# A change to a kernel

A Trainium2 kernel in Tile. Each change is traced through the code before it is run; then its result is given, and at the end why.

## The inputs

From the reference program:

~~~python
D_MODEL = 1024
BATCH = 1
SEQ = 128
DEPTH = 1
DEC_BATCH = 1
DEC_SEQ = 1024
PAST_LEN = 128
GRID_W = 64
N_DIR = 2
RWKV_HEADS = 8
RWKV_HEAD_DIM = 64
RWKV_WIDTH = RWKV_HEADS * RWKV_HEAD_DIM
DECAY_LORA = 64
ICLR_LORA = 64
GATE_LORA = 128
MLSTM_HEADS = 4
MLSTM_HEAD_DIM = 128
MLSTM_WIDTH = MLSTM_HEADS * MLSTM_HEAD_DIM
MLSTM_CHUNK = 64
D_FF = 2816
RMS_EPS = 1e-6
RWKV_GN_EPS = 64e-5
MLSTM_GN_EPS = 1e-5
DECAY_SCALE = 0.606531
RWKV_COLS = 3 * RWKV_WIDTH + N_DIR * DECAY_LORA + N_DIR * ICLR_LORA + GATE_LORA
MLSTM_COLS = 4 * MLSTM_WIDTH + 2 * N_DIR * MLSTM_HEADS
GATE_COLS = 2 * D_MODEL
IN_COLS = RWKV_COLS + MLSTM_COLS + GATE_COLS
kernel_name = 'bidir_rwkv7_mlstm_prefix_dit_step'
_first_inputs = setup_inputs
_narrow_inputs = setup_inputs
~~~

The reference program's inputs, by name, type and shape:

~~~text
x_prompt: float32 [1, 128, 1024]
x_sample: float32 [1, 1024, 1024]
c: float32 [1, 1024]
state_rwkv: float32 [1, 1, 2, 8, 64, 64]
state_mlstm_C: float32 [1, 1, 2, 4, 128, 128]
state_mlstm_n: float32 [1, 1, 2, 4, 128]
state_mlstm_m: float32 [1, 1, 2, 4]
c_ctx: float32 [1024]
ada_w: float32 [1, 1024, 6144]
ada_b: float32 [1, 6144]
norm_g: float32 [1, 4, 1024]
w_in: float32 [1, 1024, 6032]
rwkv_mu: float32 [1, 1920]
rwkv_w0: float32 [1, 2, 512]
rwkv_w_up: float32 [1, 2, 64, 512]
rwkv_a0: float32 [1, 2, 512]
rwkv_a_up: float32 [1, 2, 64, 512]
rwkv_g_up: float32 [1, 128, 512]
rwkv_kk_scale: float32 [1, 512]
rwkv_k_a: float32 [1, 512]
rwkv_r_k: float32 [1, 8, 64]
rwkv_lnx_g: float32 [1, 512]
rwkv_lnx_b: float32 [1, 512]
mlstm_conv: float32 [1, 3, 3, 1024]
mlstm_gate_b: float32 [1, 2, 2, 4]
mlstm_gn_g: float32 [1, 512]
w_branch_rwkv: float32 [1, 512, 1024]
w_branch_mlstm: float32 [1, 512, 1024]
w_out: float32 [1, 1024, 1024]
ffn_up: float32 [1, 1024, 5632]
ffn_conv: float32 [1, 3, 3, 2816]
ffn_conv_b: float32 [1, 2816]
ffn_down: float32 [1, 2816, 1024]
~~~

## The kernel

This version passes the check below. Parts that the changes do not touch are left out, as marked.

~~~python
from contextlib import ExitStack
import numpy as np
import concourse.bass as bass
import concourse.tile as tile
from concourse import mybir
F32 = mybir.dt.float32
F32R = mybir.dt.float32r
AF = mybir.ActivationFunctionType
ALU = mybir.AluOpType
PSUM = bass.MemoryType.PSUM
DRAM = bass.MemoryType.DRAM
T = 1152
NB = 9
G3 = 384
D = 1024
LC = 64
NCH = 18
DECAY = 0.606531
DFF = 2816
NFB = 22
BIG = 1.0e30
PARAM_ROWS = [
# ... lines 23 to 42 left out
def tile_kernel(tc, A, O, dbg=None, stop=None):
    with ExitStack() as ctx:
        _body(tc, ctx, A, O, dbg or {}, stop)
def _body(tc, ctx, A, O, dbg, stop):
    nc = tc.nc
    class Ordered:
        def __init__(self, eng):
            self.eng, self.on = eng, False
        def __getattr__(self, name):
            f = getattr(self.eng, name)
            return (lambda *a, **k: tc.keep_in_program_order(f(*a, **k))) if self.on else f
    v, s, gp, pe, sy = (Ordered(e) for e in (nc.vector, nc.scalar, nc.gpsimd, nc.tensor, nc.sync))
    pdma, adma, wdma = gp.dma_start, s.dma_start, s.dma_start
    def dma(*a):
        return sy.dma_start(*a)
    def pinned(it):
        for e in (v, s, gp, sy):
            e.on = True
        next(it)
        for e in (v, s, gp, sy):
            e.on = False
    dpool = ctx.enter_context(tc.tile_pool(name="dram", bufs=1, space=DRAM))
    def dram(name, shape):
        if name in dbg:
            return dbg[name]
        return dpool.tile(list(shape), F32, name=name)
    def pool(name, bufs, stack=None):
        return (stack or ctx).enter_context(tc.tile_pool(name=name, bufs=bufs))
    cst = pool("cst", 1)
    actp = pool("actp", 1)
    rings = {}
    pst = [ExitStack()]
    def banks(**kw):
        pst[0].close()
        pst[0] = ExitStack()
        for nm, n in kw.items():
            rings[nm] = pst[0].enter_context(tc.tile_pool(name=nm, bufs=n, space=PSUM))
    def psg(shape, name="pg"):
        return rings["pg"].tile(shape, F32, tag="pg", name=name)
    def pss(shape, name="ps"):
        return rings["ps"].tile(shape, F32, tag="ps", name=name)
    def psf(shape, name="pf"):
        return rings["pf"].tile(shape, F32, tag="pf", name=name)
    ctx.callback(lambda: pst[0].close())
    banks(pg=3, ps=5)
    def xrows(b):
        return A["x_prompt"][0] if b == 0 else A["x_sample"][0][128 * (b - 1):128 * b]
# ... lines 90 to 120 left out
    cr = crp.tile([128, 8, 2], F32, name="cr")
# ... lines 122 to 124 left out
    def load_x(b):
        xt = xp.tile([128, D], F32, name="xt", tag="xt", bufs=NB)
        dma(xt, xrows(b))
        xts.append(xt)
    ident = cst.tile([128, 128], F32, name="ident")
# ... lines 130 to 132 left out
    sel = cst.tile([128, 2], F32, name="sel")
# ... lines 134 to 137 left out
    eps6 = cst.tile([128, 1], F32, name="eps6")
    gp.memset(eps6, 1e-6)
    mhalf = cst.tile([128, 8], F32, name="mhalf")
    gp.memset(mhalf, -0.5)
    par = cst.tile([128, 512], F32, name="par")
# ... lines 143 to 170 left out
    load_params(0, 1, pdma, prow.tile([128, 128], F32, name="prow"))
    prow2 = prow.tile([128, 384], F32, name="prow2")
    def P(nm, i=0, n=1):
        return par[:, off[nm] + i:off[nm] + i + n]
    ones = cst.tile([128, 128], F32, name="ones")
    gp.memset(ones, 1.0)
    blk = cst.tile([128, 128], F32, name="blk")
# ... lines 178 to 180 left out
    msk = cst.tile([128, 2, 128], F32, name="msk")
# ... lines 182 to 190 left out
    AS = [actp.tile([128, 2, 8, G3], F32R, name=f"act{g}") for g in range(3)]
    modT = cst.tile([128, 48, 2], F32, name="modT")
    sc = cst.tile([128, 8, 32], F32, name="sc")
# ... lines 194 to 196 left out
    def mod_cols(c0, n, parts, aw_, rowpool, ps_):
# ... lines 198 to 208 left out
        row = rowpool.tile([128, n], F32, name="mrow", tag="mrow", bufs=1)
# ... lines 210 to 219 left out
    def ng(i):
        return P("norm_g", 8 * i, 8).unsqueeze(2).to_broadcast([128, 8, 2])
    def make_scale(name, blk0, i, plus):
        t_ = cst.tile([128, 8, 2], F32, name=name)
        v.scalar_tensor_tensor(t_, modT[:, blk0:blk0 + 8, :], plus, ng(i), op0=ALU.add, op1=ALU.mult)
        return t_
    def rows_out(i, src):
        for c in range(2):
            dma(grd[i, c].rearrange("(k p) -> p k", p=128), src[:, :, c])
    def rows_in(i, tiles):
        for c, t_ in enumerate(tiles):
            dma(t_, grd[i, c:c + 1, :].to_broadcast([128, D]))
        return tiles
    sc1 = cst.tile([128, 8, 2], F32, name="sc1")
    sh1 = modT[:, 0:8, :]
    wa2 = A["ada_w"][0][:, 0:2 * D].rearrange("(p k) (a n) -> p k a n", k=8, a=2)
    def mods1(f):
        aw = awp.tile([128, 8, 2, 128], F32, name="aw")
        dma(aw, wa2[:, :, :, 128 * f:128 * f + 128])
        pm = pss([128, 256], "pmod")
        for k in range(8):
            j = 32 * (k % 4)
            pe.matmul(pm[j:j + 32], sc[:, k, :], aw[:, k].rearrange("p a n -> p (a n)"), start=(k < 4),
                      stop=(k >= 4), tile_position=(0, j))
        row = crp.tile([128, 256], F32, name="mrow", tag="mrow", bufs=3)
        s.activation(row, pm, AF.Copy)
        return row
    def mods1b(f, row):
        pt = pss([128, 2, 2], "pmt")
        for j in range(2):
            pe.matmul(pt[:, j, :], row[:, 128 * j:128 * j + 128], sel, start=True, stop=True)
        v.tensor_tensor(modT[:, f:f + 9:8, :], pt, par[:, off["ada_b"] + f:off["ada_b"] + f + 9:8].unsqueeze(2)
                        .to_broadcast([128, 2, 2]), op=ALU.add)
        v.scalar_tensor_tensor(sc1[:, f, :], modT[:, 8 + f, :], 1.0, P("norm_g", f).to_broadcast([128, 2]),
                               op0=ALU.add, op1=ALU.mult)
    def rstd_of(src, dst, eps, n):
        s.activation(dst, src, AF.Sqrt, bias=eps[:src.shape[0]], scale=1.0 / n)
        v.reciprocal(dst, dst)
    ssx = crp.tile([128, NB], F32, name="ssx")
    def norm_x(g):
        g3 = slice(3 * g, 3 * g + 3)
        for b in range(3 * g, 3 * g + 3):
            sq = xp.tile([128, D], F32, name="sq", tag="sq", bufs=2)
            if g == 1:
                v.scalar_tensor_tensor(sq, xts[b], 1.0, xts[b], op0=ALU.mult, op1=ALU.mult,
                                       accum_out=ssx[:, b:b + 1])
            else:
                s.activation(sq, xts[b], AF.Square, accum_out=ssx[:, b:b + 1])
        rstd_of(ssx[:, g3], ssx[:, g3], eps6, D)
        for b in range(3 * g, 3 * g + 3):
            v.tensor_scalar(xts[b], xts[b], ssx[:, b:b + 1], None, op0=ALU.mult)
    def mod_x(g, fs=range(8)):
        for f in fs:
# ... lines 273 to 276 left out
            hf = xp.tile([128, 3, 128], F32, name="hf0", tag="hf0", bufs=4)
# ... lines 278 to 292 left out
    def stage():
        return zst[0].tile([128, T], F32, name="zraw", tag="zraw")
    nsplit = [0]
    def split_w(srcs, nk, ncol, pool_=None, tag="w", bufs=2):
        raw = wp.tile([128, nk, ncol], F32, name="wraw", tag="wlo", bufs=4)
# ... lines 298 to 301 left out
        if pool_ is None:
            hi = wp.tile([128, nk, ncol], F32R, name="whi", tag="whi", bufs=2)
            lo = wp.tile([128, nk, ncol], F32R, name="wlo", tag="wlo", bufs=4)
        else:
            hi = pool_.tile([128, nk, ncol], F32R, name="whi", tag=tag + "hi", bufs=bufs)
            lo = pool_.tile([128, nk, ncol], F32R, name="wlo", tag=tag + "lo", bufs=bufs)
# ... lines 308 to 310 left out
    def kp(src):
        return src.rearrange("(k p) n -> p k n", p=128)
    PARTS = ((0, 0), (0, 1), (1, 0))
    def mm_split(out, wt, at, nk):
        i, last = 0, 3 * nk - 1
        for (hw, ha) in PARTS:
            for k in range(nk):
                pe.matmul(out, wt(hw, k), at(ha, k), start=(i == 0), stop=(i == last))
                i += 1
    def gemm_part(w2, g, evac, ncol=128, nk=8, ps_=None):
        pt = (ps_ or psg)([128, G3])
        mm_split(pt[:ncol], lambda h, k: w2[h][:, k, :], lambda h, k: AS[g][:, h, k, :], nk)
        evac(g, pt)
    def gemm_block(src, evac, nk=8, ncol=128, ps_=None):
        w2 = split_w([kp(src)], nk, ncol)
        for g in range(3):
            gemm_part(w2, g, evac, ncol, nk, ps_)
    w_in = A["w_in"][0]
    WL = cst.tile([128, NCH, 2, 4], F32, name="WL")
    hmu = cst.tile([128, 15], F32, name="hmu")
    omu = cst.tile([128, 15], F32, name="omu")
    v.tensor_scalar(hmu, P("rwkv_mu", 0, 15), 0.5, None, op0=ALU.mult)
    v.tensor_scalar(omu, P("rwkv_mu", 0, 15), -1.0, 1.0, op0=ALU.mult, op1=ALU.add)
    oka = cst.tile([128, 4], F32, name="oka")
    SEG = ((0, 128), (128, T))
    def zr_evac(i, raw, dst):
        def evac(g, pt):
            s.activation(raw[:, G3 * g:G3 * g + G3], pt, AF.Copy)
            s.activation(dst[:, G3 * g:G3 * g + G3], pt, AF.Identity, scale=omu[:, i:i + 1])
        return evac
    def zr_shift(i, raw, dst):
        for a, b in SEG:
            v.scalar_tensor_tensor(dst[:, a + 1:b], raw[:, a:b - 1], hmu[:, i:i + 1], dst[:, a + 1:b],
                                   op0=ALU.mult, op1=ALU.add)
            v.scalar_tensor_tensor(dst[:, a:b - 1], raw[:, a + 1:b], hmu[:, i:i + 1], dst[:, a:b - 1],
                                   op0=ALU.mult, op1=ALU.add)
    def zr_block(i, dst):
        raw = stage()
        gemm_block(w_in[:, 128 * i:128 * i + 128], zr_evac(i, raw, dst))
        zr_shift(i, raw, dst)
# ... lines 351 to 353 left out
    rws = [xp.tile([128, T], F32, name=f"raw{i}") for i in (12, 13)]
# ... lines 355 to 378 left out
        for (w2, _), pt in zip(first, pts):
# ... lines 380 to 382 left out
    for (_, ev), pt in zip(first, pts):
# ... lines 384 to 403 left out
    rst = pp.tile([128, 6, LC], F32, name="rst")
    gp.memset(rst, 1.0)
    gp.memset(rst[:, :, 0:1], 0.0)
    def stack(x, name):
        xs = []
        for d in range(2):
            r, q = slice(64 * d, 64 * d + 64), slice(64 - 64 * d, 128 - 64 * d)
            xd = pp.tile([128, T], F32R, name=f"{name}{d}")
            s.activation(xd[r], x[r], AF.Copy)
            v.tensor_tensor(xd[q], x[r], xd[r].bitcast(F32), op=ALU.subtract)
            xs.append(xd)
        return xs
# ... lines 416 to 423 left out
    def solve(r, d, e, spare=None):
        NI = 96
        q = slice(NI * r, NI * r + NI)
        edma = pdma if e is gp else dma
        Lf = sp.tile([NI, 1024], F32, name="La", tag="L", bufs=3)
        Xf = sp.tile([NI, 1024], F32, name="Lb", tag="L", bufs=3) if spare is None else spare[:NI, :1024]
        edma(Lf, Ad[d, q])
        L = Lf.rearrange("n (j i) -> n j i", i=32)
        X = Xf.rearrange("n (i c) -> n i c", c=32)
        e.memset(Xf, 0.0)
        e.memset(Xf[:, 0:1024:33], 1.0)
        tmp = sp.tile([NI, 256], F32, name="tmp", tag="tmp", bufs=2)
# ... lines 436 to 446 left out
    def zg(f, ps_=None):
        sg = stage()
        def evac(g, pt):
            s.activation(sg[:, G3 * g:G3 * g + G3], pt, AF.Tanh, scale=0.5)
        gemm_block(w_in[:, 3984 + 128 * f:4112 + 128 * f], evac, ps_=ps_)
        adma(sgz[f], sg)
    def zm_gates(_):
        gt = stage()
        gb = pp.tile([16, 1], F32, name="gb")
        dma(gb, A["mlstm_gate_b"].rearrange("l a d h -> (l a d h)").unsqueeze(1))
        def evac(g, pt):
            s.activation(gt[:16, G3 * g:G3 * g + G3], pt[:16], AF.Identity, bias=gb)
        gemm_block(w_in[:, 3968:3984], evac, ncol=16)
        adma(gtd, gt[:16])
    def zm_o(f):
        so = stage()
        def evac(g, pt):
            s.activation(so[:, G3 * g:G3 * g + G3], pt, AF.Sigmoid)
        gemm_block(w_in[:, 3456 + 128 * f:3584 + 128 * f], evac)
        adma(sod[:, :, f, :].rearrange("b p t -> p b t"), so.rearrange("p (b t) -> p b t", t=128))
    def zm_v(f):
        vf = stage()
        def evac(g, pt):
            s.activation(vf[:, G3 * g:G3 * g + G3], pt, AF.Copy)
# ... lines 471 to 479 left out
    def zm_qk(f):
        raw = stage()
        acc = qap.tile([128, T], F32, name="qacc")
        def evac(g, pt):
            s.activation(raw[:, G3 * g:G3 * g + G3], pt, AF.Copy)
            s.activation(acc[:, G3 * g:G3 * g + G3], pt, AF.Copy, scale=P("mlstm_conv", 8 * 4 + f))
        gemm_block(w_in[:, 1920 + 128 * f:2048 + 128 * f], evac)
        for _ in conv_taps(v, raw, acc, lambda t: P("mlstm_conv", 8 * t + f)):
            pass
        s.activation(acc, acc, AF.Silu)
        adma(qkd[:, :, f, :].rearrange("b p t -> p b t"), acc.rearrange("p (b t) -> p b t", t=128))
    def wl_pos(d, g):
        if d == 0:
            return [(slice(6 * g, 6 * g + 6), slice(0, 6), None)]
        if g == 0:
            return [(slice(0, 2), slice(0, 2), -1), (slice(14, 18), slice(2, 6), -1)]
        return [(slice(14 - 6 * g + 0, 20 - 6 * g), slice(0, 6), -1)]
    FILL = [[(zm_o, 0), (zm_qk, 0), (zm_gates, 0), (zm_qk, 1)],
# ... lines 498 to 501 left out
    for p in range(4):
        pc = slice(128 * p, 128 * p + 128)
        wraw = stage()[:, 0:512]
        wup = [pp.tile([128, 4, 128], F32R, name=f"wup{i}", tag=f"wup{i}") for i in range(2)]
# ... lines 506 to 512 left out
        kt = pp.tile([128, T], F32, name="kt", tag="kt")
        zr_block(4 + p, kt)
        rt = pp.tile([128, T], F32, name="rt", tag="rt")
        zr_block(p, rt)
        vt = pp.tile([128, T], F32, name="vt", tag="vt")
        zr_block(8 + p, vt)
        kk = pp.tile([128, T], F32, name="kk", tag="kk")
        sq = pp.tile([128, T], F32, name="sqk", tag="zmisc")
# ... lines 521 to 529 left out
        kds = pp.tile([128, T], F32, name="kds", tag="kds")
        rf = rst.rearrange("p c t -> p (c t)")
        for d in range(2):
            Am = pp.tile([128, NCH, LC], F32, name="Am", tag="zmisc")
            cs_ = pp.tile([128, T], F32, name="cs", tag="cs")
            at_ = pp.tile([128, T], F32, name="at", tag="at")
# ... lines 536 to 545 left out
            for g in range(3):
# ... lines 547 to 555 left out
                KR = tp.tile([128, 6, 2, LC], F32, name="KR", tag="KR")
                BK = tp.tile([128, 6, 2, LC], F32, name="BK", tag="BK")
# ... lines 558 to 594 left out
            if p == 3 and d == 1:
                solve(2, d, v, pp.tile([128, T], F32, name="Lb", tag="kk"))
            elif p > 0:
                solve(p - 1, d, gp)
            if d == 0:
                fill = iter(FILL[p])
                fn, f = next(fill)
                fn(f)
        vst = pp.tile([128, NB, 128], F32, name="vst", tag="zmisc")
# ... lines 604 to 625 left out
        def load(f):
            w2s[f] = split_w([kp(w_in[:, 3984 + 128 * f:4112 + 128 * f])], 8, 128)
# ... lines 628 to 644 left out
    def fill(n):
        for _ in range(n):
            next(zq, None)
    banks(pg=2, ps=3, pf=3)
    zsc.close()
# ... lines 650 to 652 left out
    ysum = yhp.tile([128, NCH, 4, 64], F32, name="ysum", tag="yh")
    mk = pool("mk", 1, mpc)
    gT = [mk.tile([128, 128], F32, name=f"gT{i}") for i in range(3)]
    decb = mk.tile([128, 72], F32, name="decb")
# ... lines 657 to 659 left out
    TTs = [[ysp.tile([128, 4, 2, LC], F32, name=f"TT{d}{i}") for i in range(2)] for d in range(2)]
    ABs = [[ysp.tile([128, 4, 2, LC], F32, name=f"AB{d}{i}") for i in range(2)] for d in range(2)]
# ... lines 662 to 668 left out
    ORDER = [(0, 1), (1, 0)] + [(2 + i, 17 - i) for i in range(16)]
    HP = [(p, h, slice(64 * h, 64 * h + 64)) for p in range(4) for h in range(2)]
    def new_suv(n):
        suv = cp.tile([128, 2, 2, 2, 4, LC], F32, name="suv", tag="suv", bufs=2)
        for d in range(2):
            c = ORDER[n][d]
            for h in range(2):
                r = slice(64, 128) if h == 0 else slice(0, 64)
                src = Vd[h, c * LC:c * LC + LC].rearrange("t p n -> t (p n)")
                pdma(suv[r, d, h].rearrange("t x p n -> t x (p n)"),
                     src.unsqueeze(1).to_broadcast([64, 2, 4 * LC]))
        return suv
    def state_load():
        st = rp.tile([128, 2, 4, 64], F32, name="st0", tag="yt")
        for d in range(2):
            dma(st[:, d], A["state_rwkv"][0, 0, d].rearrange("(p h) i j -> (h i) p j", h=2))
        return st
    def init_state(st, suv):
        if st is None:
            for h in range(2):
                gp.memset(suv[64 * h:64 * h + 64, :, h, 0], 0.0)
            return
        pt = pss([128, 2, 4, 64], "pst")
        for d in range(2):
            for p, h, hr in HP:
                pe.matmul(pt[hr, d, p, :], st[hr, d, p, :], ident[hr, hr], start=True, stop=True)
        for h in range(2):
            hr = slice(64 * h, 64 * h + 64)
            v.tensor_copy(suv[hr, :, h, 0], pt[hr])
    class Front:
        pass
    def loads(n, d):
        c = ORDER[n][d]
        q = Front()
        q.KA = cp.tile([128, 4, 2, 128], F32, name="KA", tag="KA", bufs=4)
# ... lines 704 to 706 left out
        q.BK = cp.tile([128, 4, 128], F32, name="BKs", tag="BKs")
# ... lines 708 to 710 left out
        q.XN = cp.tile([128, 4, 32], F32, name="XN", tag="XN", bufs=4)
# ... lines 712 to 720 left out
    def scores(n, d, q):
# ... lines 722 to 729 left out
        q.A0 = cp.tile([128, 4, 32], F32, name="A0", tag="A0")
# ... lines 731 to 739 left out
        q.BT = cp.tile([128, 4, 128], F32, name="BT", tag="BT", bufs=3)
        s.activation(q.BT, pt, AF.Copy)
    def merge(qs):
        HT = cp.tile([128, 4, 32], F32, name="HT", tag="HT")
# ... lines 744 to 764 left out
    def back(n, qs, suv, suv_next, parts):
# ... lines 766 to 769 left out
        Pm = cp.tile([128, 2, 4, LC], F32, name="Pm", tag="Pm", bufs=1)
        s.activation(Pm, pt, AF.Copy, scale=-1.0)
        next(parts)
        pt = pss([128, 2, 4, LC], "pU")
        for d, q in enumerate(qs):
# ... lines 775 to 777 left out
        s.activation(suv[64:128, :, 1, 1], pt[64:128], AF.Copy)
        next(parts)
        pn = pss([128, 2, 4, LC], "pN")
        for d, q in enumerate(qs):
# ... lines 782 to 784 left out
        sn = cp.tile([128, 2, 4, LC], F32, name="sn", tag="sn2", bufs=1)
# ... lines 786 to 790 left out
        py = pss([128, 2, 4, LC], "pY")
# ... lines 792 to 795 left out
        for d in range(2):
# ... lines 797 to 800 left out
            else:
                v.tensor_tensor(ysum[:, c], py[:, d], ysum[:, c], op=ALU.add)
        next(parts)
        return sn
    def finish_ctx(sn):
        pt = pss([128, 2, 4, 64], "pfs")
        for d in range(2):
            for p, h, hr in HP:
                pe.matmul(pt[hr, d, p, :], sn[hr, d, p, :], ident[hr, hr], start=True, stop=True)
        so = rp.tile([128, 2, 4, 64], F32, name="so", tag="yt")
        v.tensor_copy(so, pt)
        for d in range(2):
            dma(O["s_rwkv"][0, 0, d].rearrange("(p h) i j -> (h i) p j", h=2), so[:, d])
    gup = rp.tile([128, 512], F32, name="gup", bufs=1)
    dma(gup, A["rwkv_g_up"][0])
    def rpost(b):
        bs = slice(128 * b, 128 * b + 128)
        y = ysum[:, 2 * b:2 * b + 2].rearrange("t c p n -> t (c p) n")
        sgd = rp.tile([128, 128], F32, name="sgd2", tag="sgd2", bufs=2)
        dma(sgd, sgdd[:, bs])
        mu = rp.tile([128, 8], F32, name="ymu", tag="ymu", bufs=2)
# ... lines 822 to 824 left out
        sq = rp.tile([128, 8, 64], F32, name="sqy", tag="bon")
        s.activation(sq, y, AF.Square)
        va = rp.tile([128, 8], F32, name="yva", tag="yva", bufs=2)
# ... lines 828 to 832 left out
        bon = rp.tile([128, 4, 128], F32, name="bon", tag="bon")
# ... lines 834 to 846 left out
        yt = rp.tile([128, 4, 128], F32, name="yt", tag="yt")
# ... lines 848 to 854 left out
    def gates():
        gi = mg.tile([128, 128], F32, name="gi")
        gf = mg.tile([128, 128], F32, name="gf")
        gp.memset(gi, 0.0)
        gp.memset(gf, 0.0)
        for d in range(2):
            for t_, o in ((gi, 0), (gf, 8)):
                dma(t_[64 * d:64 * d + 36], gtd[o + 4 * d:o + 4 * d + 4].rearrange("h (c t) -> (h c) t", t=128))
        yield
        bb = mg.tile([128, 128], F32, name="bb")
# ... lines 865 to 870 left out
        GG = mg.tile([128, 128], F32, name="GG")
        bG = mg.tile([128, 2], F32, name="bG")
# ... lines 873 to 884 left out
        for d in range(2):
            rr = mg.tile([4, NB, 2], F32, name=f"rr{d}")
            dma(rr, red[d].rearrange("(h c) x -> h c x", c=NB))
            rrs.append(rr)
            m0 = mg.tile([4, 1], F32, name=f"m0{d}")
# ... lines 890 to 892 left out
        for d, (rr, m0) in enumerate(zip(rrs, m0s)):
            mm = mg.tile([4, NB + 2], F32, name=f"mm{d}")
            mpv = mg.tile([4, NB], F32, name=f"mpv{d}")
# ... lines 896 to 907 left out
        mc = mg.tile([128, 1], F32, name="mc")
# ... lines 909 to 912 left out
        mx = mg.tile([128, 1], F32, name="mx")
# ... lines 914 to 919 left out
        LSC = -0.5 * float(np.log(128.0))
        mcs = mg.tile([128, 1], F32, name="mcs")
# ... lines 922 to 924 left out
        dc = mg.tile([128, 1], F32, name="dc")
# ... lines 926 to 932 left out
        yield
        for i, (t_, o) in enumerate(zip((gg, em, gg), gT)):
            pt = psf([128, 128], "pgt")
            pe.transpose(pt, t_, ident)
            if i == 0:
                v.tensor_scalar(o, pt, LSC, None, op0=ALU.add)
# ... lines 939 to 944 left out
    def between(n):
# ... lines 946 to 956 left out
        m = merge(qs)
        next(m)
        if due:
            due.pop(0)()
        fill(2)
        next(m)
        yield
    POST = {1: 0, 11: 4, 12: 5, 13: 3, 14: 6, 15: 2, 16: 7}
# ... lines 965 to 969 left out
    for _ in merge(fr[0]):
        pass
    suv = new_suv(0)
    init_state(None, suv)
    gate, due = gates(), []
    pe.on = True
    for n in range(len(ORDER)):
# ... lines 977 to 985 left out
        if n in POST:
            r = rpost(POST[n])
            next(r)
            due.append(lambda r=r: next(r))
        if n in (3, 4, 5, 6, 8, 10):
            pinned(gate)
# ... lines 992 to 997 left out
    mbig = mf.tile([128, 2, 128], F32, name="mbig", bufs=1)
# ... lines 999 to 1007 left out
    h0 = mp.tile([128, 4, 128], F32, name="h0", tag="h0", bufs=1)
    hsum = []
    seen, Ss = set(), {}
    def hs_of(c):
        if c == 0:
            return h0
        if not hsum:
            hsum.append(yhp.tile([128, NB - 1, 4, 128], F32, name="hsum", tag="yh"))
        return hsum[0][:, c - 1]
    def pair(name):
        return pss([128, 2, 512], name)[:, :, 0:260].rearrange("p q (j n) -> p q j n", n=130)
    def cols(t_, d, c):
        return t_[:, 64 * d:64 * d + 36].rearrange("p (h c) -> p h c", c=NB)[:, :, c]
    class Chunk:
        pass
    def mload(d, c):
        q = Chunk()
        q.d, q.c, q.vx = d, c, None
        q.qk = mp.tile([128, 8, 128], F32, name="qk", tag="qk", bufs=3)
        dma(q.qk, qkd[c])
        q.MI = mp.tile([128, 2, 4, 128], F32, name="MI", tag="MI", bufs=4)
        for x in range(2):
            src = Mrd[x, d].rearrange("(h c) t -> h c t", c=NB)[:, c, :]
            dma(q.MI[:, x], src.unsqueeze(0).to_broadcast([128, 4, 128]))
        return q
    def values(q, dma_):
        q.vx = mp.tile([128, 4, 130], F32, name="vx", tag="vx", bufs=2)
        dma_(q.vx[:, :, 0:128], vmd[q.c])
        gp.memset(q.vx[:, :, 128:129], 1.0)
    def mfront(q):
# ... lines 1038 to 1044 left out
        if c not in Ss:
# ... lines 1046 to 1048 left out
            Ss[c] = mp.tile([128, 4, 128], F32, name="S", tag="S", bufs=8)
# ... lines 1050 to 1053 left out
        q.kw = mp.tile([128, 4, 128], F32, name="kw", tag="kw", bufs=2)
# ... lines 1055 to 1058 left out
    def mback(q, CN):
        d, c = q.d, q.c
        CN2 = mp.tile([128, 4, 130], F32, name="CN", tag=f"CN{d}")
# ... lines 1062 to 1072 left out
        den = mp.tile([128, 2, 2], F32, name="den", tag="den")
# ... lines 1074 to 1091 left out
    def mfinish(c):
        h3 = hs_of(c)
        mu = mf.tile([128, 4], F32, name="mu", tag="mu")
        v.tensor_reduce(mu, h3, axis=mybir.AxisListType.X, op=ALU.add)
        v.tensor_scalar(mu, mu, -1.0 / 128, None, op0=ALU.mult)
        sq = mf.tile([128, 4, 128], F32, name="sqm", tag="sqm")
        va = mf.tile([128, 4], F32, name="va", tag="va")
# ... lines 1099 to 1104 left out
        so = mf.tile([128, 4, 128], F32, name="som", tag="sqm")
# ... lines 1106 to 1115 left out
    def state(d, cn=None, nr=None):
        CN = mp.tile([128, 4, 130], F32, name="CN", tag=f"CN{d}")
# ... lines 1118 to 1128 left out
    def state_loads(d):
        cn = mf.tile([128, 4, 128], F32, name="cn0", tag="sqm")
        adma(cn, A["state_mlstm_C"][0, 0, d].rearrange("h v k -> v h k"))
        nr = mf.tile([4, 128], F32, name="nr0", tag="nr0")
        adma(nr, A["state_mlstm_n"][0, 0, d])
        return cn, nr
    def state_out(d, CN):
        pt = psf([128, 4, 128], "pmo")
        for h in range(4):
            pe.transpose(pt[:, h, :], CN[:, h, 0:128], ident)
        co = mf.tile([128, 4, 128], F32, name="co", tag="sqm")
        v.tensor_copy(co, pt)
        dma(O["s_C"][0, 0, d].rearrange("h v k -> v h k"), co)
        pt = psf([4, 128], "pmo2")
        pe.transpose(pt, CN[:, :, 128], ident)
        no = mf.tile([4, 128], F32, name="no", tag="nr0")
        v.tensor_copy(no, pt)
        dma(O["s_n"][0, 0, d], no)
    MORD = [(0, 0)] + [(1 + i, 8 - i) for i in range(8)]
    SEQ = [(d, cc[d]) for cc in MORD for d in range(2)]
# ... lines 1149 to 1153 left out
    rps = [rpost(b) for b in (1, 8)]
    next(rps[0])
    for q in qs[0:2]:
        mfront(q)
    next(rps[1])
    fill(2)
    fins, half = [], []
    for i, (d, c) in enumerate(SEQ):
# ... lines 1162 to 1165 left out
        if i < 2:
            next(rps[i])
            sts[d] = state(d, *sts[d])
        for m in half:
            next(m)
        half = fins[0:1]
        del fins[0:1]
        for m in half:
            next(m)
        if i + 2 < len(SEQ):
            mfront(qs[i + 2])
# ... lines 1177 to 1183 left out
    for m in half:
        next(m)
    for m in fins:
        next(m)
        fill(2)
        next(m)
    pe.on = False
    if stop == "ym":
# ... lines 1192 to 1196 left out
    with tc.tile_pool(name="br", bufs=1) as bp, tc.tile_pool(name="brl", bufs=2) as bl:
        ys = [bp.tile([128, 2, 4, T], F32R, name="y2" + nm) for nm in "mr"][::-1]
        def load_y(y2, src, dma_):
            for k in range(4):
                dma_(y2[:, 1, k].bitcast(F32), src[k])
                s.activation(y2[:, 0, k], y2[:, 1, k].bitcast(F32), AF.Copy)
                v.tensor_tensor(y2[:, 1, k], y2[:, 1, k].bitcast(F32), y2[:, 0, k].bitcast(F32), op=ALU.subtract)
# ... lines 1204 to 1209 left out
        for f in range(8):
# ... lines 1211 to 1213 left out
            for i in range(2):
                t_ = bl.tile([128, T], F32, name=f"sg{i}", tag="sg", bufs=3)
                dma(t_, sgz[8 * i + f])
                sgs.append(t_)
            for g in range(3):
                gs = slice(G3 * g, G3 * g + G3)
                for i in range(2):
# ... lines 1221 to 1223 left out
                    if i == 0 and g < 2:
                        next(mods)
                m = sgs[0][:, gs]
                gp.tensor_tensor(m, m, sgs[1][:, gs], op=ALU.add)
# ... lines 1228 to 1244 left out
    TH = 288
    X = {}
    def quarter(t_, i):
        return t_[:, 4 * TH * i:4 * TH * i + 4 * TH].rearrange("p (k t) -> p k t", t=TH)
    def f32(ap):
        return ap.bitcast(F32)
    def x_load(c, q, t, dst):
        o = 2 * TH * c + TH * t
        dma(f32(dst), h2d[q][:, :, o:o + TH])
    def x_split(c, nm, raw, hi, lo):
        s.activation(hi, f32(raw), AF.Copy)
        v.tensor_tensor(lo, f32(raw), f32(hi), op=ALU.subtract)
        X[nm, c] = (hi, lo)
    def x_tmp():
        return xap.tile([128, T], F32, name="xs", tag="ua").rearrange("p (k t) -> p k t", t=TH)
    def x_sub(e, out, a, b):
        e.tensor_tensor(out, f32(a), f32(b), op=ALU.subtract)
        return out
    def modulate(xh, b):
        c = 0 if b == 0 else 1
        for q in range(2):
            pt = (pss if b < NB - 1 else psg)([128, 4, 128], "ptx")
            for j in range(4):
                f = 4 * q + j
                pe.transpose(pt[:, j, :], xh[:, 128 * f:128 * f + 128], ident)
            if q == 0 or b == NB - 1:
                hf = wt.tile([128, 4, 128], F32, name="hf", tag="hf", bufs=1)
            else:
                hf = wp.tile([128, 8, 128], F32, name="hf", tag="whi", bufs=2)[:, 0:4]
            for j in range(4):
                f = 4 * q + j
                if j % 2:
                    s.activation(hf[:, j, :], pt[:, j, :], AF.Identity, scale=sc2[:, f, c:c + 1],
                                 bias=sh2[:, f, c:c + 1])
                else:
                    v.tensor_scalar(hf[:, j, :], pt[:, j, :], sc2[:, f, c:c + 1], sh2[:, f, c:c + 1],
                                    op0=ALU.mult, op1=ALU.add)
            dma(h2d[q][:, :, 128 * b:128 * b + 128], hf)
    with tc.tile_pool(name="wo", bufs=1) as wop:
        gr = rows_in(0, [wop.tile([128, D], F32, name=f"grow{c}") for c in range(2)])
        wo2 = [split_w([A["w_out"][0][128 * k:128 * k + 128].unsqueeze(1)], 1, D, wop, f"wo{k}", 1) for k in range(8)]
        def wo_mm(pts, blocks):
            for k in range(8):
                for b in blocks:
                    g, o = divmod(b, 3)
                    for q in range(2):
                        for i, (ha, hw) in enumerate(((0, 0), (0, 1), (1, 0))):
                            pe.matmul(pts[b][q], AS[g][:, ha, k, 128 * o:128 * o + 128],
                                      wo2[k][hw][:, 0, 512 * q:512 * q + 512], start=(k == 0 and i == 0),
                                      stop=(k == 7 and i == 2))
        aw_ = lambda: wp.tile([128, D], F32, name="aw", tag="wlo", bufs=4)
        for blocks in ((0, 1),) + tuple((b,) for b in range(2, NB)):
            pts = {b: [psg([128, 512], "pwo") for q in range(2)] for b in blocks}
            wo_mm(pts, blocks)
            for b in blocks:
                c = 0 if b == 0 else 1
                ob = wt.tile([128, D], F32, name="ob", tag="wox")
                xt = wt.tile([128, D], F32, name="xt2", tag="xt2")
                dma(xt, xrows(b))
                ss = wt.tile([128, 2], F32, name="sso", tag="sso")
                for q in range(2):
                    pt = pts[b][q]
                    s.activation(ob[:, 512 * q:512 * q + 512], pt, AF.Square, accum_out=ss[:, q:q + 1])
                    v.tensor_tensor(ob[:, 512 * q:512 * q + 512], pt, gr[c][:, 512 * q:512 * q + 512], op=ALU.mult)
                rs = wt.tile([128, 1], F32, name="rso", tag="rso")
                v.tensor_tensor(rs, ss[:, 0:1], ss[:, 1:2], op=ALU.add)
                rstd_of(rs, rs, eps6, D)
                v.scalar_tensor_tensor(xt, ob, rs, xt, op0=ALU.mult, op1=ALU.add)
                dma(x1d[b], xt)
                s2 = wt.tile([128, 1], F32, name="s2o", tag="s2o")
                s.activation(ob, xt, AF.Square, accum_out=s2)
                rstd_of(s2, s2, eps6, D)
                v.tensor_scalar(ob, xt, s2, None, op0=ALU.mult)
                if b < NB - 1:
                    modulate(ob, b)
                    for _ in mod_cols(128 * (40 + b), 128, (8,), aw_, wt, pss):
                        pass
            if b == 5:
                x0 = actp.tile([128, 6144], F32R, name="x0", tag="act0")
                x1 = actp.tile([128, 6144], F32R, name="x1", tag="act1")
                r11, r12, r21, r22, x22l = (quarter(x0, i) for i in range(5))
                x11h, x11l, x21h, x21l, x22h = (quarter(x1, i) for i in range(5))
                for q, t, r in ((0, 0, r11), (1, 0, r21), (0, 1, r12), (1, 1, r22)):
                    x_load(0, q, t, r)
                x_split(0, "X11", r11, x11h, x11l)
                x_split(0, "X21", r21, x21h, x21l)
                x_split(0, "X22", r22, x22h, x22l)
                ta = x_sub(gp, x_tmp(), r12, r11)
                tb = x_sub(gp, x_tmp(), r22, ta)
        rows_out(1, make_scale("g2", 40, 3, 0.0))
    if stop == "h2":
        return
    up, down = A["ffn_up"][0], A["ffn_down"][0]
    banks(pg=8)
    fx = pool("fx", 1, fst)
    x2 = actp.tile([128, 6144], F32R, name="x2", tag="act2")
    xb = [quarter(x2, 4)] + [quarter(fx.tile([128, 4 * TH], F32R, name=f"xb{i}"), 0) for i in range(13)]
    def x_rest(c, ta, tb, raw, his):
        r11, r12, r21, r22 = raw
        x_split(c, "T1", ta, his[0], r11)
        tc_ = x_sub(v, x_tmp(), r22, r12)
        x_split(c, "T2", tb, his[1], r22)
        td = x_sub(v, tb, tb, r21)
        x_split(c, "T3", tc_, his[2], r12)
        x_split(c, "T4", td, his[3], r21)
    q11, q12, q21, q22 = xb[4:8]
    def x_mid():
        x_load(1, 0, 0, q11)
        x_load(1, 1, 0, q21)
        x_split(1, "X11", q11, xb[1], xb[2])
        x_split(1, "X21", q21, xb[3], xb[8])
        x_rest(0, ta, tb, (r11, r12, r21, r22), [quarter(x2, i) for i in range(4)])
    def x_late():
        x_load(1, 0, 1, q12)
        x_load(1, 1, 1, q22)
        x_split(1, "X22", q22, xb[9], xb[10])
        ta = x_sub(v, x_tmp(), q12, q11)
        tb = x_sub(v, x_tmp(), q22, ta)
        x_rest(1, ta, tb, (q11, q12, q21, q22), [xb[0]] + xb[11:14])
    PROD = ("P1", "P2", "P6", "P7", "P4", "P5", "P3")
    XOP = dict(P1="X11", P2="X21", P6="T2", P7="T3", P4="T4", P5="T1", P3="X22")
    units = [(i, m, c) for c in range(2) for i in range(2) for m in ("P1", "P2")]
    units += [(0, m, 0) for m in PROD[2:]] + [(1, "P6", 0)] + [(0, m, 1) for m in PROD[2:]] + [(1, "P6", 1)]
    units += [(1, m, c) for m in PROD[3:] for c in range(2)]
    units += [(i, m, c) for i in range(2, NFB) for m in PROD for c in range(2)]
    LATE = (1, 5, 9, 13, 17, 21)
    KO = [i for i in range(NFB) if i not in LATE] + list(LATE)
    order, last_of, first_of = [], {}, {}
    for n, (i, m, c) in enumerate(units):
        if (i, m) not in first_of:
            first_of[i, m] = n
            order.append((i, m))
        last_of[i, m] = n
    raws, HLs, s1s, nloaded, nhl = {}, {}, {}, [0], [0]
    def w_load():
        i = nloaded[0]
        nloaded[0] += 1
        ra, rv = (wp.tile([128, 8, 128], F32, name="wraw", tag="wlo", bufs=4) for _ in range(2))
        dma(ra, kp(up[:, 128 * i:128 * i + 128]))
        dma(rv, kp(up[:, DFF + 128 * i:DFF + 128 * i + 128]))
        raws[i] = (ra[:, 0:4], ra[:, 4:8], rv[:, 0:4], rv[:, 4:8])
    def hl():
        n = nhl[0]
        nhl[0] += 1
        p_, tag = ((wp, "whi"), (wt, "wox"), (wt, "xt2"))[n % 3]
        t_ = p_.tile([128, 1024], F32R, name="hl", tag=tag, bufs=2)
        return t_.rearrange("p (x k n) -> p x k n", x=2, k=4)
    def w_split(i, m):
        a11, a12, a21, a22 = raws[i]
        if m == "P6":
            s1s[i] = wt.tile([128, 4, 128], F32, name="s1", tag="hf", bufs=1)
            gp.tensor_tensor(s1s[i], a21, a22, op=ALU.add)
            gp.tensor_tensor(a21, a11, a21, op=ALU.subtract)
            v.tensor_tensor(a11, s1s[i], a11, op=ALU.subtract)
            v.tensor_tensor(a12, a12, a11, op=ALU.subtract)
        s1 = s1s.get(i)
        src = dict(P1=a11, P2=a12, P6=a11, P7=a21, P4=a22, P5=s1, P3=a12)[m]
        w = hl()
        s.activation(w[:, 0], src, AF.Copy)
        v.tensor_tensor(w[:, 1], src, f32(w[:, 0]), op=ALU.subtract)
        HLs[i, m] = w
    def conv_of(i, raw, val, ua):
        s.activation(ua, raw, AF.Identity, scale=P("ffn_conv", 22 * 4 + i), bias=P("ffn_conv_b", i))
        yield
        for _ in conv_taps(v, raw, ua, lambda t: P("ffn_conv", 22 * t + i)):
            yield
        s.activation(ua, ua, AF.Silu)
        gp.tensor_tensor(val, val, ua, op=ALU.mult)
        pdma(f2d[KO.index(i)], val)
        yield
    with tc.tile_pool(name="cv", bufs=2) as cv:
        def cvt(name):
            return (xap if name == "ua" else cv).tile([128, T], F32, name=name, tag=name)
        acts, vals = {}, {}
        def unit(i, m, c):
            w, x = HLs[i, m], X[XOP[m], c]
            t1 = slice(2 * TH * c, 2 * TH * c + TH)
            t2 = slice(2 * TH * c + TH, 2 * TH * c + 2 * TH)
            pt = psg([128, TH], "pu")
            n = 0
            for hw, hx in PARTS:
                for k in range(4):
                    pe.matmul(pt, w[:, hw, k], x[hx][:, k], start=(n == 0), stop=(n == 11))
                    n += 1
            if m == "P1" and c == 0:
                acts[i] = cvt("uraw")
            if m == "P7" and c == 0:
                vals[i] = cvt("uval")
            act, val = acts[i], vals.get(i)
            if m == "P1":
                s.activation(act[:, t2], pt, AF.Copy)
            elif m == "P2":
                v.tensor_tensor(act[:, t1], pt, act[:, t2], op=ALU.add)
            elif m == "P6":
                v.tensor_tensor(act[:, t2], pt, act[:, t2], op=ALU.add)
            elif m == "P7":
                v.tensor_tensor(val[:, t2], pt, act[:, t2], op=ALU.add)
            elif m == "P4":
                v.tensor_tensor(val[:, t1], val[:, t2], pt, op=ALU.subtract)
            elif m == "P5":
                v.tensor_tensor(val[:, t2], pt, val[:, t2], op=ALU.add)
                v.tensor_tensor(act[:, t2], pt, act[:, t2], op=ALU.add)
            else:
                v.tensor_tensor(act[:, t2], pt, act[:, t2], op=ALU.add)
        def conv(i):
            yield from conv_of(i, acts.pop(i), vals.pop(i), cvt("ua"))
        def put_off(i):
            dma(latd[LATE.index(i), 0], acts.pop(i))
            dma(latd[LATE.index(i), 1], vals.pop(i))
            yield
        SWEEPS = ((0, 4), (4, 3), (7, 2))
        NS = 15
        fgs = {}
        def f_group(sw, j):
            n = min(6, NFB - 6 * j)
            b0, nb = SWEEPS[sw]
            t_ = actp.tile([128, 2, 6, 512], F32R, name="fg", tag=f"act{(1, 0, 2, 1)[j]}")
            ts = slice(128 * b0, 128 * b0 + 128 * nb)
            for o in range(0, n, 2):
                hi, lo = (t_[:, x, o:o + 2, 0:128 * nb] for x in range(2))
                dma(f32(lo), f2d[6 * j + o:6 * j + o + 2, :, ts].rearrange("k p t -> p k t"))
                s.activation(hi, f32(lo), AF.Copy)
                v.tensor_tensor(lo, f32(lo), f32(hi), op=ALU.subtract)
                yield
            fgs[sw, j] = t_
        def wd_split(k, hi=None, lo=None):
            raw = wp.tile([128, D], F32, name="wraw", tag="wlo", bufs=4)
            dma(raw, down[128 * KO[k]:128 * KO[k] + 128])
            if hi is None:
                hi = wp.tile([128, D], F32R, name="whi", tag="whi", bufs=2)
                lo = wp.tile([128, D], F32R, name="wlo", tag="wlo", bufs=4)
            s.activation(hi, raw, AF.Copy)
            v.tensor_tensor(lo, raw, f32(hi), op=ALU.subtract)
            return hi, lo
        pe.on = True
        conving, ns, wds = None, 0, {}
        w_load()
        w_load()
        for u, (i, m, c) in enumerate(units):
            if u == 4:
                modulate(ob, NB - 1)
                x_mid()
            while ns < len(order) and (ns < 4 if u < 4 else first_of[order[ns]] <= u + 9) and \
                    (ns < 6 or last_of[order[ns - 6]] < u):
                w_split(*order[ns])
                ns += 1
                j = nloaded[0]
                if j < NFB and all((j - 2, p_) in HLs for p_ in PROD):
                    w_load()
            if u == 8:
                x_late()
            unit(i, m, c)
            if conving:
                next(conving, None)
            if (m, c) == ("P3", 1):
                if conving:
                    for _ in conving:
                        pass
                conving = (put_off if i in LATE else conv)(i)
            if i == NFB - 1 and c == 1 and m == "P6":
                g0 = f_group(0, 0)
                next(g0)
            if i == NFB - 1 and c == 1 and m == "P4":
                wds[0] = wd_split(0)
        for _ in conving:
            pass
        wds[1] = wd_split(1)
        for _ in g0:
            pass
    fst.close()
    banks(pg=8)
    with tc.tile_pool(name="fd", bufs=1) as fd, tc.tile_pool(name="fo", bufs=2) as fo:
        gr = rows_in(1, [fd.tile([128, D], F32, name=f"grow{c}") for c in range(2)])
        res = {}
        def late_convs():
            for j, i in enumerate(LATE):
                raw, val = (fo.tile([128, T], F32, name=nm, tag=nm) for nm in ("lraw", "lval"))
                dma(raw, latd[j, 0])
                dma(val, latd[j, 1])
                yield from conv_of(i, raw, val, fd.tile([128, T], F32, name="lua", tag="lua"))
        late = late_convs()
        def out_half(b, q, pt, ob, ss):
            qs = slice(512 * q, 512 * q + 512)
            s.activation(ob[:, qs], pt, AF.Square, accum_out=ss[:, q:q + 1])
            v.tensor_tensor(ob[:, qs], pt, gr[min(b, 1)][:, qs], op=ALU.mult)
        def out_norm(b, x, ob, ss):
            out = O["y_prompt"][0] if b == 0 else O["y_sample"][0][128 * (b - 1):128 * b]
            rs = ss[:, 2:3]
            s.activation(rs, ss[:, 1:2], AF.Sqrt, bias=ss[:, 0:1], scale=1.0 / D)
            v.reciprocal(rs, rs)
            for q in range(2):
                qs = slice(512 * q, 512 * q + 512)
                v.scalar_tensor_tensor(x[:, qs], ob[:, qs], rs, x[:, qs], op0=ALU.mult, op1=ALU.add)
                (dma, adma)[q](out[:, qs], x[:, qs])
        def down_mm(pt, sw, k, o, q, w, first, last):
            j, kk = divmod(k, 6)
            f = fgs[sw, j]
            for i, (hw, hf) in enumerate(PARTS):
                pe.matmul(pt, f[:, hf, kk, 128 * o:128 * o + 128], w[hw][:, 512 * q:512 * q + 512],
                          start=(first and i == 0), stop=(last and i == 2))
        def w_next(sw, k):
            if k < NS:
                wds[k] = wd_split(k)
            elif sw == 0:
                res[k] = wd_split(k, *(fd.tile([128, D], F32R, name=f"wr{x}{k}") for x in range(2)))
        for sw, (b0, nb) in enumerate(SWEEPS):
            pd = [[psg([128, 512], "pfd") for q in range(2)] for o in range(nb)]
            no = NFB - 3 if sw == 0 else NS
            for k in range(no):
                if k in (2, 7, 13):
                    for _ in f_group(sw, (k + 4) // 5):
                        pass
                if k + 2 < NFB:
                    w_next(sw, k + 2)
                w = wds.pop(k) if k < NS else res[k]
                for o in range(nb):
                    for q in range(2):
                        down_mm(pd[o][q], sw, k, o, q, w, k == 0, False)
                for _ in range(5):
                    next(late, None)
            if sw == 0:
                w_next(sw, NFB - 1)
            for o in range(nb):
                b = b0 + o
                if o == nb - 2 and sw < 2:
                    for k in range(2):
                        w_next(sw + 1, k)
                x = fo.tile([128, D], F32, name="x", tag="x")
                dma(x, x1d[b])
                ob = fo.tile([128, D], F32, name="ob", tag="ob")
                ss = fo.tile([128, 3], F32, name="sso", tag="sso")
                for q in range(2):
                    for k in range(no, NFB):
                        down_mm(pd[o][q], sw, k, o, q, res[k], False, k + 1 == NFB)
                    out_half(b, q, pd[o][q], ob, ss)
                    if q == 0:
                        v.tensor_scalar(ss[:, 0:1], ss[:, 0:1], 1.0 / D, 1e-6, op0=ALU.mult, op1=ALU.add)
                out_norm(b, x, ob, ss)
            if sw < 2:
                for _ in f_group(sw + 1, 0):
                    pass
        pe.on = False
_INS = ['x_prompt', 'x_sample', 'c', 'state_rwkv', 'state_mlstm_C', 'state_mlstm_n', 'state_mlstm_m', 'c_ctx',
        'ada_w', 'ada_b', 'norm_g', 'w_in', 'rwkv_mu', 'rwkv_w0', 'rwkv_w_up', 'rwkv_a0', 'rwkv_a_up',
        'rwkv_g_up', 'rwkv_kk_scale', 'rwkv_k_a', 'rwkv_r_k', 'rwkv_lnx_g', 'rwkv_lnx_b', 'mlstm_conv',
        'mlstm_gate_b', 'mlstm_gn_g', 'w_branch_rwkv', 'w_branch_mlstm', 'w_out', 'ffn_up', 'ffn_conv',
        'ffn_conv_b', 'ffn_down']
_OUTS = [("y_prompt", (1, 128, 1024)), ("y_sample", (1, 1024, 1024)), ("s_rwkv", (1, 1, 2, 8, 64, 64)),
         ("s_C", (1, 1, 2, 4, 128, 128)), ("s_n", (1, 1, 2, 4, 128)), ("s_m", (1, 1, 2, 4))]
def kernel(**inputs):
    import concourse.bacc as bacc
    from concourse.bass_utils import run_bass_kernel_spmd
    nc = bacc.Bacc("TRN2", target_bir_lowering=False, num_devices=1)
    arrays, A = {}, {}
    for name in _INS:
        a = np.ascontiguousarray(inputs[name])
        arrays[f"in_{name}"] = a
        A[name] = nc.dram_tensor(f"in_{name}", a.shape, mybir.dt.from_np(a.dtype), kind="ExternalInput").ap()
    O = {n: nc.dram_tensor(n, sh, F32, kind="ExternalOutput").ap() for n, sh in _OUTS}
    with tile.TileContext(nc) as tc:
        tile_kernel(tc, A, O)
    r = run_bass_kernel_spmd(nc, [arrays], core_ids=[0])
    return tuple(r.results[0][n] for n, _ in _OUTS)
~~~

## The check

Each version is built for the chip and then run in the instruction-level simulator with its race detector on. The run must end, and the outputs must be finite and agree with the reference within bounds. A version can fail by a data race, a semaphore race, a deadlock, NaN or inf, wrong values, a read of memory that it has not written, or a refusal by the build. The simulator fills memory that was never written with NaN and refuses most reads of bytes that still belong to an earlier tile. Tile gives a tile its slot at its first write; tiles of one tag take their slots in the order in which the code first writes them, while other ready work may be reordered; a deadlock over slots is found when the kernel is built.

## Change 1, to the kernel above

~~~diff
--- before.py
+++ after.py
@@ -1458,15 +1458,15 @@
         def f_group(sw, j):
             n = min(6, NFB - 6 * j)
             b0, nb = SWEEPS[sw]
-            t_ = actp.tile([128, 2, 6, 512], F32R, name="fg", tag=f"act{(1, 0, 2, 1)[j]}")
+            t_ = actp.tile([128, 2, 6, 512], F32R, name="fg", tag=f"act{(1, 0, 2)[(4 * sw + j) % 3]}")
             ts = slice(128 * b0, 128 * b0 + 128 * nb)
+            fgs[sw, j] = t_
             for o in range(0, n, 2):
                 hi, lo = (t_[:, x, o:o + 2, 0:128 * nb] for x in range(2))
                 dma(f32(lo), f2d[6 * j + o:6 * j + o + 2, :, ts].rearrange("k p t -> p k t"))
                 s.activation(hi, f32(lo), AF.Copy)
                 v.tensor_tensor(lo, f32(lo), f32(hi), op=ALU.subtract)
                 yield
-            fgs[sw, j] = t_
         def wd_split(k, hi=None, lo=None):
             raw = wp.tile([128, D], F32, name="wraw", tag="wlo", bufs=4)
             dma(raw, down[128 * KO[k]:128 * KO[k] + 128])
@@ -1551,22 +1551,31 @@
             pd = [[psg([128, 512], "pfd") for q in range(2)] for o in range(nb)]
             no = NFB - 3 if sw == 0 else NS
             for k in range(no):
-                if k in (2, 7, 13):
+                if k in (2, 7):
                     for _ in f_group(sw, (k + 4) // 5):
                         pass
+                if k == 13:
+                    g3 = f_group(sw, 3)
+                    next(g3)
+                if k == no - 1:
+                    next(g3)
                 if k + 2 < NFB:
                     w_next(sw, k + 2)
                 w = wds.pop(k) if k < NS else res[k]
                 for o in range(nb):
                     for q in range(2):
                         down_mm(pd[o][q], sw, k, o, q, w, k == 0, False)
-                for _ in range(5):
+                for _ in range(3 + k % 2):
                     next(late, None)
+            for _ in late:
+                pass
             if sw == 0:
                 w_next(sw, NFB - 1)
             for o in range(nb):
                 b = b0 + o
                 if o == nb - 2 and sw < 2:
+                    for _ in f_group(sw + 1, 0):
+                        pass
                     for k in range(2):
                         w_next(sw + 1, k)
                 x = fo.tile([128, D], F32, name="x", tag="x")
@@ -1580,9 +1589,6 @@
                     if q == 0:
                         v.tensor_scalar(ss[:, 0:1], ss[:, 0:1], 1.0 / D, 1e-6, op0=ALU.mult, op1=ALU.add)
                 out_norm(b, x, ob, ss)
-            if sw < 2:
-                for _ in f_group(sw + 1, 0):
-                    pass
         pe.on = False
 _INS = ['x_prompt', 'x_sample', 'c', 'state_rwkv', 'state_mlstm_C', 'state_mlstm_n', 'state_mlstm_m', 'c_ctx',
         'ada_w', 'ada_b', 'norm_g', 'w_in', 'rwkv_mu', 'rwkv_w0', 'rwkv_w_up', 'rwkv_a0', 'rwkv_a_up',
~~~

### Trace

Step 1. The hunks, in order.
- `f_group` tag: `(1, 0, 2, 1)[j]` becomes `(1, 0, 2)[(4 * sw + j) % 3]`. This touches the slots act0, act1 and act2 of `actp` (bufs=1).
- `fgs[sw, j] = t_` moves from the generator's end to before its loop.
- The k loop calls full groups only at k = 2 and 7. Group 3 is opened at k = 13 with one `next(g3)`, and a second `next(g3)` comes at k = no-1.
- `late` advances by `3 + k % 2` per k instead of 5, and is drained by `for _ in late` after the loop.
- `f_group(sw + 1, 0)` moves from after the tail loop to `o == nb - 2`, ahead of the two `w_next(sw + 1, k)` calls.
- The old block at the end of the sweep is removed.

Step 2. The tags by hand. Sweep 0: j=0..3 has indices 0,1,2,3, giving act1, act0, act2, act1, as before. Sweep 1: indices 4,5,6,7 mod 3 = 1,2,0,1 give act0, act2, act1, act0. Sweep 2: indices 8,9,10,11 mod 3 = 2,0,1,2 give act2, act1, act0, act2. The sequence is 1,0,2 repeated, so each group takes the slot of the group three before it. The shape [128,2,6,512] is unchanged, 24576 bytes per partition, as is x0's 6144 × 4. No growth.

Step 3. Does any group take a slot whose old holder still has readers later in program order? That would form a cycle where such a reader is queued behind a matmul that reads the new group, since `pe.on` keeps TensorE in order.
- (0,3) takes act1 at k=13 from (0,0), whose readers are k=0..5. They are issued earlier.
- (1,0) takes act0 in sweep 0's tail at o=2, from (0,1), read at k=6..11 of the main loop. The tail reads k=19..21 only, which is group 3 on act1. No conflict.
- (1,1) at k=2 takes act2 from (0,2), read at k=12..17. With no=19, those reads are in sweep 0's main loop.
- (1,2) at k=7 takes act1 from (0,3), whose last reads are sweep 0's tails, all issued.
- (1,3) at k=13 takes act0 from (1,0), read at k=0..5.
- (2,0) in sweep 1's tail at o=1 takes act2 from (1,1), k=6..11. The remaining tails read k=15..21, groups 2 and 3 on act1 and act0. Not act2.
- (2,1) takes act1 from (1,2) and (2,2) takes act0 from (1,3), both after sweep 1's tails. (2,3) takes act2 from (2,0) at k=13.

Every holder listed here has its last reader written before the newcomer's first write.

Step 4. Is every pair written before its matmul reads it, now that `fgs` is set early? Group 3 has n = min(6, 22-18) = 4, so o = 0 and 2: two yields. The first `next(g3)` at k=13 loads kk 0,1 (k=18,19); the second loads kk 2,3 (k=20,21). For sweep 0, no-1 = 18: the second next precedes the k=18 matmul, which reads kk=0 from the first pair; the tails read 19..21. For sweeps 1 and 2, no-1 = 14: the second next is at k=14 and the tails read k=15..21. Groups 1 and 2 are run to the end at k=2 and 7, before their first readers k=6 and 12. Group 0 of sweep 0 is advanced once, then finished by `for _ in g0`, before sweep 0. All bytes of columns 0..128*nb are written under the tile that `down_mm` looks up.

Step 5. Do the f2d rows exist when the groups load them? KO puts 16 ordinary blocks at rows 0..15 and LATE at rows 16..21. Rows 16 and 17 are read by group 2 at k=7, rows 18 and 19 by group 3's first pair, rows 20 and 21 by its second. The slower pace makes this the main question. Let Y be the number of nexts for one `conv_of`; its `pdma(f2d...)` runs within the Yth. The tap generator's lines are left out, so Y is not printed directly.

The old version is stated to pass. It read rows 18..21 at k=13 after 13 × 5 = 65 nexts, and all six late rows were then necessarily written, or never-written DRAM would have been read. So 6Y ≤ 65, hence Y ≤ 10.

Step 6. New counts against that bound.
- Before k=7: 3+4+3+4+3+4+3 = 24 nexts; two convolutions need at most 20.
- Before k=13: 13 × 3 + 6 = 45; four need at most 40.
- Before k=18: 18 × 3 + 9 = 63; six need at most 60.

Each read follows its write in program order, so Tile adds the RAW wait on the f2d tile. The later drain finds nothing left, or harmlessly finishes it. In sweeps 1 and 2 `late` is exhausted; `next(late, None)` returns None and the drain is empty.

Step 7. Could the plain `next(g3)` raise StopIteration? The generator has two yields and two calls in every sweep: k=13 and k=18, then 13 and 14 twice. Neither reaches the end.

Step 8. Neighbours of the moved group. On SyncE its loads come before the load of `x`; on ScalarE and VectorE its splits come before `out_half`. They wait on sweep main-loop matmuls k ≤ 11, never on the tail matmuls or on output work issued later. For sw=0, (1,0) reads rows 0..5, finished long before. The two `w_next` calls keep their order in tags whi (bufs 2) and wlo (bufs 4), and their earlier holders are wds entries popped by k=14. PSUM rings `pd` are not altered, and 4 × 2 = 8 banks remain the maximum. No circular wait forms.

Step 9. Late convolution tiles: lraw and lval rotate over two buffers, lua over one. Their order is the same and only their pacing moves. `latd` was written by `put_off` before, the last one drained by `for _ in conving`. The operands remain fp32 on the same engines. A f32 copy rounded to F32R and its subtraction are the same instructions, so values do not change.

Step 10. Removed block: its group loads are now earlier, and Tile's waits follow the tiles. Is the first group of the next sweep present before k=0 of that sweep? For sw=0, o=2 is reached as nb=4; for sw=1, o=1 as nb=3. Each occurs exactly once.

Step 11. Weighing. No fault has been met. The riskiest access is the load of f2d rows 20 and 21 at k=18 under the slower convolution pace, closed by `for _ in range(3 + k % 2)` giving 63 nexts against at most 60. Next is act0's reuse inside sweep 0's tail, closed by the mod-3 rotation. The forecast is that the version passes.

Verdict before the run: it passes the check (chance of passing: 94 in 100).

### Result

The version passed the check. It also gave the right result on a Trainium2 chip.

## Why change 1 passed

A near version produced NaN or inf:

~~~text
NonfiniteError: f2d_91 has 131072 nan elements, 100%
~~~

From that version to this one:

~~~diff
--- before.py
+++ after.py
@@ -1461,4 +1461,5 @@
             t_ = actp.tile([128, 2, 6, 512], F32R, name="fg", tag=f"act{(1, 0, 2)[(4 * sw + j) % 3]}")
             ts = slice(128 * b0, 128 * b0 + 128 * nb)
+            fgs[sw, j] = t_
             for o in range(0, n, 2):
                 hi, lo = (t_[:, x, o:o + 2, 0:128 * nb] for x in range(2))
@@ -1467,5 +1468,4 @@
                 v.tensor_tensor(lo, f32(lo), f32(hi), op=ALU.subtract)
                 yield
-            fgs[sw, j] = t_
         def wd_split(k, hi=None, lo=None):
             raw = wp.tile([128, D], F32, name="wraw", tag="wlo", bufs=4)
@@ -1552,7 +1552,12 @@
             no = NFB - 3 if sw == 0 else NS
             for k in range(no):
-                if k in (2, 7, 13):
+                if k in (2, 7):
                     for _ in f_group(sw, (k + 4) // 5):
                         pass
+                if k == 13:
+                    g3 = f_group(sw, 3)
+                    next(g3)
+                if k == no - 1:
+                    next(g3)
                 if k + 2 < NFB:
                     w_next(sw, k + 2)
~~~

The tightest place is the read of `f2d` rows 20 and 21. Those rows are written by the fifth and sixth deferred convolutions, through `pdma(f2d[KO.index(i)], val)`, and these now advance by only `3 + k % 2` calls per `k`. The line that keeps the read right is `if k == no - 1:` with `next(g3)`, which in sweep 0 holds the second pair back to `k` = 18.

The near version ran all of group 3 at `k` = 13, after 45 calls. Its message, "f2d_91 has 131072 nan elements, 100%", fits one whole pair load: 2 rows × 128 × 512. So neither row of the pair had been written.

With Y calls per convolution, the old pace gives 6Y ≤ 65, hence Y ≤ 10. Rows 18 and 19 cannot both be missing at that Y. Rows 20 and 21 both missing needs 5Y > 45. Together these give Y = 10, although the lines of `conv_taps` are left out.

Rows 18 and 19 then need 40 calls and have 45 at `k` = 13. Row 21 needs 60 and has 63 at `k` = 18. Tile orders a read only after a write already traced, so the program order of these lines decides. That rule comes from the code and the language, and the message confirms it.

The trace in hindsight. The forecast was right. Steps 5 and 6 decided it: the bound Y ≤ 10 and the counts 24, 45 and 63 all recount correctly. Step 5 worked around the left-out `conv_taps` by relying on the earlier version's pass; the near version's message now fixes Y at 10, so the bound was exact and the margin at `k` = 18 is three calls.

Step 8 is false in "their earlier holders are wds entries popped by k=14". For `wlo` in sweep 0 the last four holders are the raw tiles of `w_next` for 18 to 21, read by their own splits; no cycle follows. The result settles the doubts over slots and the suspended generator.

To carry over. When a change slows a generator that writes DRAM rows or moves a load of them, count the generator's calls before each load against the calls its write needs, pair by pair, since a load traced before the write gets no wait.
